# A change to a kernel

A Trainium2 kernel in raw Bass. Each change is traced through the code before it is run; then its result is given, and at the end why.

## The inputs

From the reference program:

~~~python
D_MODEL = 1024
BATCH = 1
SEQ = 256
DEPTH = 1
CHUNK = 64
D_MIX = D_MODEL
N_GROUPS = 4
GROUP_W = D_MIX // N_GROUPS
HEAD_DIM = 64
FOX_HEADS = GROUP_W // HEAD_DIM
FOX_DH = HEAD_DIM
Q_BLOCK = 128
FOX_BIAS_INIT = 2.0
GDN_HEADS = GROUP_W // HEAD_DIM
GDN_DK = HEAD_DIM
GDN_DV = HEAD_DIM
GDN_CONV = 4
HG_HEADS = GROUP_W // HEAD_DIM
HG_DK = HEAD_DIM
HG_DV = HEAD_DIM
HG_KW = HG_HEADS * HG_DK
GLA_HEADS = GROUP_W // HEAD_DIM
GLA_DV = HEAD_DIM
GLA_DK = HEAD_DIM // 2
GLA_KW = GLA_HEADS * GLA_DK
GLA_RANK = 16
GLA_NORM = 16.0
LA_BLOCK = 16
D_FF = ((8 * D_MODEL // 3 + 255) // 256) * 256
FFN_CONV = 3
EPS = 1e-6
IN_SIZES = (
    3 * GROUP_W, FOX_HEADS,
    3 * GROUP_W, GDN_HEADS, GDN_HEADS, GROUP_W,
    HG_KW, HG_KW, GROUP_W, GROUP_W,
    2 * GLA_KW, GROUP_W, GLA_RANK, GROUP_W,
)
IN_COLS = sum(IN_SIZES)
A_HEADS = 8
A_HEAD_DIM = 64
A_WIDTH = A_HEADS * A_HEAD_DIM
MOBA_BLOCK = 256
MOBA_TOPK = 3
MOBA_Q_CHUNK = 32
B_HEADS = 8
B_NOPE = 64
B_ROPE = 32
def setup_inputs(seed=0):
    out = dict(first_inputs(seed))
    for name, value in second_inputs(seed + 1).items():
        if name != "x":
            out[name + "_2"] = value
    return out
def setup_inputs(seed=0):
    import zlib
    import numpy as np
    out = dict(_drawn_inputs(seed))
    spreads = {}
    factors = {'fox_b_f': 19.006,
     'gla_b_gk': 4.737,
     'ffn_conv_b': 4.253,
     'mix_norm_g_2': 8.0,
     'q_norm_g_2': 8.0,
     'kv_norm_g_2': 8.0,
     'ffn_norm_g_2': 43.766,
     'final_norm_g_2': 7.497}
    for name, (base, spread) in spreads.items():
        noise = np.random.default_rng([zlib.crc32(name.encode()), seed]).standard_normal(out[name].shape)
        drawn = base * np.exp(spread * noise) if base else spread * noise
        out[name] = jnp.asarray(drawn.astype(out[name].dtype))
    for name, factor in factors.items():
        out[name] = (out[name] * factor).astype(out[name].dtype)
    return out
~~~

## The kernel

This version passes the check below. Parts that the changes do not touch are left out, as marked.

~~~python
import math
import numpy as np
import concourse.bass as bass
from concourse import mybir
F32 = mybir.dt.float32
I32 = mybir.dt.int32
U32 = mybir.dt.uint32
ALU = mybir.AluOpType
ACT = mybir.ActivationFunctionType
AX = mybir.AxisListType
DEBUG = ()
S = 256
D = 1024
DFF = 2816
EPS = 1e-6
BIG = 1e30
TWO_PI = 2.0 * math.pi
PI_A = 6.28125
PI_B = 0.00193500518798828125
PI_C = TWO_PI - PI_A - PI_B
ROUND = 12582912.0
SLOT = 2048
NSLOTS = 5
FIRST_COLS = [
    ("gdn_b", 4), ("gdn_a", 4), ("fox_f", 4), ("gla_gk", 16), ("hg_f", 256),
    ("hg_q", 256), ("gla_q", 128), ("gla_k", 128),
    ("hg_i", 256), ("gla_v", 256),
    ("fox_q", 256), ("fox_k", 256),
    ("fox_v", 256), ("gdn_z", 256),
    ("hg_g", 256), ("gla_g", 256),
]
FIRST_AT = {}
_o = 0
for _n, _w in FIRST_COLS:
    FIRST_AT[_n] = _o
    _o += _w
NP1 = _o
FIRST_GROUPS = [284, 512, 512, 512, 512, 512]
SECOND_GROUPS = [512] * 7 + [416]
NP2 = 4000
CONST_AT = {}
def constant_block():
# ... lines 43 to 45 left out
    def put(name, a):
        CONST_AT[name] = (sum(x.shape[1] for x in parts), a.shape[1])
        parts.append(np.ascontiguousarray(a, dtype=np.float32))
    put("ident", (p == f) * 1.0)
    put("tri", (p <= f) * 1.0)
    put("ones", np.ones((128, 128)))
    put("iota", np.tile(np.arange(128.0), (128, 1)))
    put("half", np.full((128, 16), -0.5))
    freq_a = np.float32(10000.0) ** (-np.arange(0, 64, 2, dtype=np.float32) / np.float32(64))
    freq_b = np.float32(10000.0) ** (-np.arange(0, 32, 2, dtype=np.float32) / np.float32(32))
    put("freq", np.tile(np.concatenate([freq_a, freq_b])[None, :], (128, 1)))
    causal = np.where(f <= p, 0.0, -BIG)
    put("causal", np.concatenate([causal, np.zeros((128, 128)), causal], 1))
    put("striu", (p > f) * 1.0)
    put("tri64", (p <= f) * (p // 64 == f // 64) * 1.0)
# ... lines 61 to 77 left out
CONSTS = constant_block()
NCONST = CONSTS.shape[1]
COLS = [("norm1", 8), ("norm2", 8), ("mix", 8), ("ffn", 8), ("qn", 2), ("kvn", 1), ("foxq", 1), ("foxk", 1),
        ("gconv", 24), ("fconv", 132), ("fbias", 44)]
COL_AT = {}
# ... lines 83 to 86 left out
NCOLS = _o
ROWS = [("foxo", 64), ("gdno", 64), ("hgo", 64), ("glao", 64), ("alog", 4), ("dtb", 4), ("foxb", 4), ("glab", 128)]
ROW_AT = {}
# ... lines 90 to 93 left out
NROWS = _o
def n_pieces(widths):
    return [(g, half, w) for g, w in enumerate(widths) for half in range(2)]
class Lane:
    def __init__(self, eng, sem):
        self.e = eng
        self.sem = sem
        self.n = 0
        self.past = {}
    def wait(self, *marks):
        for m in marks:
            if m is None:
                continue
            if type(m) is list:
                self.wait(*m)
                continue
            sem, value = m
            if self.past.get(id(sem), 0) < value:
                self.e.wait_ge(sem, value)
                self.past[id(sem)] = value
    def mark(self, ins):
        ins.then_inc(self.sem, 1)
        self.n += 1
        return (self.sem, self.n)
    def now(self):
        return (self.sem, self.n)
class Banks:
    def __init__(self, tensors, pe):
        self.free = [(t, None) for t in tensors]
        self.pe = pe
    def take(self):
        t, m = self.free.pop(0)
        self.pe.wait(m)
        return t
    def give(self, t, m):
        self.free.append((t, m))
class Ring:
    def __init__(self, lane, tensor, sems, loads):
        self.lane, self.tensor, self.sems, self.loads = lane, tensor, sems, loads
        self.issued = 0
        self.taken = 0
        self.freed = 0
        for _ in range(NSLOTS):
            self.issue(None)
    def issue(self, mark):
        if self.issued >= len(self.loads):
            return
        k = self.issued % NSLOTS
        src = self.loads[self.issued]
        self.lane.wait(mark)
        n = src.shape[1]
        self.lane.e.dma_start(self.tensor[:, k * SLOT:k * SLOT + n], src).then_inc(self.sems[k], 16)
        self.issued += 1
    def take(self):
        i = self.taken
        self.taken += 1
        k = i % NSLOTS
        n = self.loads[i].shape[1]
        return self.tensor[:, k * SLOT:k * SLOT + n], (self.sems[k], 16 * (i // NSLOTS + 1))
    def give(self, mark):
        self.freed += 1
        self.issue(mark)
class Arena:
    def __init__(self, tensor, size):
        self.t, self.size, self.at = tensor, size, 0
    def take(self, *shape):
        n = int(np.prod(shape))
        assert self.at + n <= self.size, (self.at, n, self.size)
        ap = self.t[:, self.at:self.at + n]
        self.at += n
        if len(shape) == 2:
            return ap.rearrange("p (a b) -> p a b", a=shape[0])
        if len(shape) == 3:
            return ap.rearrange("p (a b c) -> p a b c", a=shape[0], b=shape[1])
        return ap
    def reset(self):
        self.at = 0
def bc(ap, *shape):
    return ap.broadcast_to([ap.shape[0], *shape])
def program(nc, d, out, dbg):
    tensors = {}
    def sbuf(name, n, dt=F32):
        return nc.alloc_sbuf_tensor(name, [128, n], dt)
    V = Lane(nc.vector, nc.alloc_semaphore("vector_done"))
    A = Lane(nc.scalar, nc.alloc_semaphore("scalar_done"))
    P = Lane(nc.tensor, nc.alloc_semaphore("tensor_done"))
    G = Lane(nc.gpsimd, nc.alloc_semaphore("gpsimd_done"))
    Y = Lane(nc.sync, nc.alloc_semaphore("sync_done"))
    banks = Banks([nc.alloc_psum_tensor(f"bank{i}", [128, 512], F32) for i in range(8)], P)
    cst = sbuf("cst", NCONST)
    cols = sbuf("cols", NCOLS)
    rows = sbuf("rows", NROWS)
    X = sbuf("X", 2 * D)[:, :].rearrange("p (t n) -> p t n", t=2)
    HT = sbuf("HT", 2 * D)[:, :].rearrange("p (c n) -> p c n", c=8)
    ring_t = sbuf("ring", NSLOTS * SLOT)
    small = sbuf("small", 1024)
    tempo = Arena(small, 1024)
    ARENA = 33536
    arena = Arena(sbuf("arena", ARENA), ARENA)
    def K(name):
        a, n = CONST_AT[name]
        return cst[:, a:a + n]
    def C(name, i=0, n=1):
        a, _ = COL_AT[name]
        return cols[:, a + i:a + i + n]
    def R(name):
        a, n = ROW_AT[name]
        return rows[:, a:a + n]
    ident = K("ident")
    ones = K("ones")
    s_in = nc.alloc_semaphore("inputs_landed")
    s_x = nc.alloc_semaphore("x_landed")
    xin = d["x"].rearrange("b (t p) n -> p (b t) n", p=128)
    nc.scalar.dma_start(X[:, :, :], xin).then_inc(s_x, 16)
    nc.scalar.dma_start(cst[:, :], d["consts"]).then_inc(s_in, 16)
    nc.scalar.dma_start(cols[:, :], d["cols"]).then_inc(s_in, 16)
    nc.scalar.dma_start(rows[:, :], d["rows"]).then_inc(s_in, 16)
    in_mark = (s_in, 48)
    x_mark = (s_x, 16)
    loads = []
    def list_loads(flat, sizes):
        at = 0
        for n in sizes:
            loads.append(flat[at:at + 128 * n].rearrange("(p n) -> p n", p=128))
            at += 128 * n
    list_loads(d["w_in_t"], [2048] * 3)
    list_loads(d["w_in_n"], [4 * w for _, _, w in n_pieces(FIRST_GROUPS)])
    list_loads(d["w_out_n"], [2048] * 4)
    list_loads(d["w_up_t"], [2048] * 22)
    list_loads(d["w_down_n"], [2048] * 11)
    list_loads(d["w_in2_n"], [4 * w for _, _, w in n_pieces(SECOND_GROUPS)])
    list_loads(d["w_a_n"], [2048] * 2)
    list_loads(d["w_b_n"], [2048] * 2)
    list_loads(d["w_out2_n"], [2048] * 4)
    list_loads(d["w_query_t"], [2048] * 8)
    list_loads(d["sub_t"], [2048])
    for q in range(64):
        for name in ("expert_u", "expert_v"):
            loads.append(d[name][q])
    ring = Ring(Y, ring_t, [nc.alloc_semaphore(f"slot{i}_landed") for i in range(NSLOTS)], loads)
    for lane in (V, A, P, G):
        lane.wait(in_mark, x_mark)
    turn = [0]
    def copy_out(dst, src, after, scale=None):
        turn[0] += 1
        if turn[0] % 2:
            A.wait(after)
            if scale is None:
                return A.mark(nc.scalar.copy(dst, src))
            return A.mark(nc.scalar.activation(dst, src, ACT.Copy, scale=scale))
        V.wait(after)
        if scale is None:
            return V.mark(nc.vector.tensor_copy(dst, src))
        return V.mark(nc.vector.tensor_scalar(dst, src, scale, None, ALU.mult))
    def v(ins):
        return V.mark(ins)
    def a(ins):
        return A.mark(ins)
    nv, na, nt, ng = nc.vector, nc.scalar, nc.tensor, nc.gpsimd
    def power_mhalf(ap, after):
        n = ap.shape[-1]
        G.wait(after)
        return G.mark(ng.tensor_tensor(ap, ap, K("half")[:, 0:n], ALU.pow))
    def barrier():
        marks = [lane.now() for lane in (V, A, P, G)]
        for lane in (V, A, P, G):
            lane.wait(*marks)
        return marks
    def norm_to_T(src, src_mark, gain, dst):
        ss = tempo.take(2)
        junk = arena.take(2, D)
        xs = arena.take(2, D)
        for t in range(2):
            A.wait(src_mark)
            m = a(na.activation(junk[:, t, :], src[:, t, :], ACT.Square, accum_out=ss[:, t:t + 1]))
        V.wait(m)
        m = v(nv.tensor_scalar(ss, ss, 1.0 / D, EPS, ALU.mult, ALU.add))
        m = power_mhalf(ss, m)
        V.wait(m)
        marks = []
        for t in range(2):
            m = v(nv.tensor_scalar(xs[:, t, :], src[:, t, :], ss[:, t:t + 1], None, ALU.mult))
            for q in range(2):
                b = banks.take()
                P.wait(m)
                for i in range(4):
                    c = 4 * q + i
                    tr = nt.transpose(b[:, i * 128:(i + 1) * 128], xs[:, t, c * 128:(c + 1) * 128], ident)
                pm = P.mark(tr)
                got = []
                use_a = q == 0
                for i in range(4):
                    c = 4 * q + i
                    o_ap = dst[:, c, t * 128:(t + 1) * 128]
                    i_ap = b[:, i * 128:(i + 1) * 128]
                    if use_a:
                        A.wait(pm)
                        cm = a(na.activation(o_ap, i_ap, ACT.Copy, scale=C(gain, c)))
                    else:
                        V.wait(pm)
                        cm = v(nv.tensor_scalar(o_ap, i_ap, C(gain, c), None, ALU.mult))
                banks.give(b, cm)
                marks.append(cm)
        return marks
    def project_n(hT, h_marks, widths, sink, chunks=8, per=4):
        for g, w in enumerate(widths):
            pieces = []
# ... lines 301 to 303 left out
            for t in range(2):
                b = banks.take()
                P.wait(h_marks)
                for c in range(chunks):
                    ap, m = pieces[c // per]
# ... lines 309 to 316 left out
                yield
    def to_heads_T(srcs, after, dst, rows_n, scale=None):
        marks = []
        for k0 in range(0, len(srcs), 4):
# ... lines 321 to 331 left out
        return marks
    def head_rstd(src, n_heads, width, after, mean=True, scale=1.0, sq=None):
        if sq is None:
            sq = arena.take(2, n_heads * width)
        ss = tempo.take(2 * n_heads)
# ... lines 337 to 348 left out
    def heads(ap, w=64):
        return ap.rearrange("p t (h w) -> p t h w", w=w)
    def over(sc, w=64):
        return sc.unsqueeze(3).broadcast_to([128, sc.shape[1], sc.shape[2], w])
    def out_norm(o, o_mark, gain, dst, gate=None, gate_mark=None):
        V.wait(p1_marks)
        r, m = head_rstd(o, 4, 64, o_mark)
# ... lines 356 to 366 left out
        return m
    def attention(n_heads, qT, kT, vN, scale, o, bias=None, ready=None):
        sums = tempo.take(2 * n_heads)
        mx = tempo.take(2 * n_heads)
# ... lines 371 to 387 left out
            m = v(nv.scalar_tensor_tensor(out=sc[k], in0=b[:, 0:384], scalar=scale, in1=K("causal"),
                                          op0=ALU.mult, op1=ALU.add))
# ... lines 390 to 435 left out
    marks_out = []
    def run(*gens):
        live = list(gens)
        while live:
            for g in list(live):
                try:
                    next(g)
                except StopIteration:
                    live.remove(g)
    def soft_terms(dst, x, after):
        V.wait(after)
        m = v(nv.scalar_tensor_tensor(out=dst, in0=x, scalar=-1.0, in1=x, op0=ALU.mult, op1=ALU.min))
        A.wait(m)
        m = a(na.activation(dst, dst, ACT.Exp))
        A.wait(m)
        return a(na.activation(dst, dst, ACT.Ln, bias=1.0))
    def log_sigmoid(dst, x, after):
        m = soft_terms(dst, x, after)
        V.wait(m)
        return v(nv.scalar_tensor_tensor(out=dst, in0=x, scalar=0.0, in1=dst, op0=ALU.min, op1=ALU.subtract))
    h_marks = norm_to_T(X, x_mark, "norm1", HT)
# ... lines 457 to 463 left out
    MIX = HT.rearrange("p c n -> p (c n)").rearrange("p (t n) -> p t n", t=2)
    p1_marks = [None] * 6
    def cols_of(name):
        at = FIRST_AT[name]
        return P1[:, :, at:at + dict(FIRST_COLS)[name]]
# ... lines 469 to 471 left out
    def gdn_conv():
        cm = []
        for piece in range(3):
            ap, m = ring.take()
            w = ap.rearrange("p (c n) -> p c n", c=8)
            b = banks.take()
            P.wait(m, h_marks)
            for k in range(2):
                for c in range(8):
# ... lines 481 to 511 left out
    def first_projection():
        def sink(g, t, b, pm):
            at = sum(FIRST_GROUPS[:g])
            w = FIRST_GROUPS[g]
            m = copy_out(P1[:, t, at:at + w], b[:, 0:w], pm)
            banks.give(b, m)
            p1_marks[g] = (p1_marks[g] or []) + [m]
        yield from project_n(HT, h_marks, FIRST_GROUPS, sink)
# ... lines 520 to 523 left out
    def gdn():
# ... lines 525 to 528 left out
        qk_r, m1 = head_rstd(qkv[:, :, 0:512], 8, 64, state["qkv"], mean=False, sq=sq)
# ... lines 530 to 555 left out
        pm = P.mark(mm)
# ... lines 557 to 576 left out
        s_ko = tempo.take(2, 4)
        V.wait(m1, mb, em)
        m = v(nv.tensor_tensor(s_kb, qk_r[:, :, 4:8], beta, ALU.mult))
        v(nv.tensor_tensor(s_ko, qk_r[:, :, 4:8], ek, ALU.mult))
# ... lines 581 to 601 left out
        for src, dst, mm_ in ((kn, knT, mk), (kb, kbT, mk), (qn, qnT, mq), (qi, qiT, mq)):
# ... lines 603 to 606 left out
        for t in range(2):
# ... lines 608 to 623 left out
            AD = arena.take(4, 128)
            QK = arena.take(4, 128)
# ... lines 626 to 637 left out
        U = [arena.take(4, 128) for _ in range(2)]
        T = [arena.take(4, 128) for _ in range(2)]
        um, tmk = [None] * 2, [None] * 2
        om = [[None] * 6 for _ in range(2)]
        off_free = [[None] * 6 for _ in range(2)]
        def make_off(t, lev):
            AD, QK, m = tile[t]
            G.wait(m, off_free[t][lev - 2] if lev >= 2 else None)
            om[t][lev] = G.mark(ng.tensor_tensor(
                offs[t][lev % 2], AD, K(f"pair{lev}").unsqueeze(1).broadcast_to([128, 4, 128]), ALU.mult))
# ... lines 648 to 650 left out
        for t in range(2):
# ... lines 652 to 655 left out
            b = banks.take()
            P.wait(um[t])
            for h in range(4):
                tr = nt.transpose(b[:, h * 128:(h + 1) * 128], U[t][:, h, :], ident)
# ... lines 660 to 666 left out
        for lev in range(1, 6):
            for t in range(2):
# ... lines 669 to 680 left out
                b = banks.take()
                P.wait(ym, um[t])
                for h in range(4):
                    mm = nt.matmul(b[:, h * 128:(h + 1) * 128], Yb[t][:, h, :], U[t][:, h, :], start=True, stop=True)
# ... lines 685 to 702 left out
        wm, u_m = [], []
        for t in range(2):
            b = banks.take()
            P.wait(um[t], mg)
            for h in range(4):
                mm = nt.matmul(b[0:64, h * 128:(h + 1) * 128], kg[:, t, h * 64:(h + 1) * 64], U[t][:, h, :],
# ... lines 709 to 728 left out
        for j in range(4):
# ... lines 730 to 733 left out
            else:
                b = banks.take()
                P.wait(wm[t], s_m)
                for h in range(4):
                    mm = nt.matmul(b[:, h * 64:(h + 1) * 64], wT[t][0:64, h, :], now[0:64, h * 64:(h + 1) * 64],
# ... lines 739 to 799 left out
    def decayed(nb, qT, kT, t_marks, loga, l_mark, vN, v_mark, hm, done):
# ... lines 801 to 807 left out
        AT = [arena.take(4, 128) for _ in range(2)]
        E = [arena.take(nb, 256) for _ in range(2)]
        Q = [arena.take(nb, 256) for _ in range(2)]
# ... lines 811 to 825 left out
        for lev in range(8):
# ... lines 827 to 850 left out
            if lev < 7:
                for t in range(2):
                    b = banks.take()
                    P.wait(qm, half)
                    for h in range(4):
                        mm = nt.matmul(b[:, h * 128:(h + 1) * 128], Kl[k][:, h, t * 128:(t + 1) * 128],
# ... lines 857 to 863 left out
            else:
                XT = arena.take(4, 128)
                b = banks.take()
                P.wait(qm, half)
                for h in range(4):
                    mm = nt.matmul(b[:, h * 128:(h + 1) * 128], Kl[k][:, h, 0:128], Q[k][:, h // hpb, 128:256],
# ... lines 870 to 883 left out
        pm = P.mark(mm)
# ... lines 885 to 908 left out
        def done(o, m):
            state["mix2"] = out_norm(o, m, "hgo", MIX[:, :, 512:768], g, gm)
# ... lines 911 to 916 left out
        pm = P.mark(tr)
# ... lines 918 to 928 left out
        pm = P.mark(mm)
# ... lines 930 to 948 left out
        def done(o, m):
            state["mix3"] = out_norm(o, m, "glao", MIX[:, :, 768:1024], g, gm)
# ... lines 951 to 953 left out
        at = FIRST_AT["fox_q"]
# ... lines 955 to 990 left out
    s_gk = nc.alloc_semaphore("w_gk_landed")
    def fox_after_projection():
        yield from first
        yield from fox()
    barrier()
    arena.at = mixers_at
    run(gdn(), fox_after_projection())
    barrier()
    arena.at = mixers_at
# ... lines 1000 to 1016 left out
    x_marks = []
    def add_to_x(g, t, b, pm):
        V.wait(pm)
        m = v(nv.tensor_tensor(X[:, t, g * 512:(g + 1) * 512], X[:, t, g * 512:(g + 1) * 512], b[:, :], ALU.add))
        banks.give(b, m)
        x_marks.append(m)
    def dump(name, ap, marks):
        if name in dbg:
            s = nc.alloc_semaphore("dbg_" + name)
            A.wait(marks)
            nc.scalar.dma_start(dbg[name], ap).then_inc(s, 16)
            A.wait((s, 16))
# ... lines 1029 to 1031 left out
    MT = arena.take(8, 256)
# ... lines 1033 to 1037 left out
    h_marks = norm_to_T(X, x_marks, "norm2", HT)
# ... lines 1039 to 1046 left out
    for i in range(22):
        ap, m = ring.take()
        w = ap.rearrange("p (c n) -> p c n", c=8)
        b = banks.take()
        P.wait(m, h_marks)
        for k in range(2):
            for c in range(8):
                mm = nt.matmul(b[:, k * 256:(k + 1) * 256], w[:, c, k * 128:(k + 1) * 128], HT[:, c, :],
                               start=(c == 0), stop=(c == 7))
        pm = P.mark(mm)
# ... lines 1057 to 1090 left out
        pm = P.mark(mm)
# ... lines 1092 to 1094 left out
        for hf in range(2):
# ... lines 1096 to 1100 left out
    h_marks = norm_to_T(X, x_marks, "mix", HT)
# ... lines 1102 to 1107 left out
    s_pos = nc.alloc_semaphore("positions_landed")
# ... lines 1109 to 1126 left out
        for part in (PI_B, PI_C):
# ... lines 1128 to 1141 left out
    def sink2(g, t, b, pm):
        w = SECOND_GROUPS[g]
        m = copy_out(P2[:, t, g * 512:g * 512 + w], b[:, 0:w], pm)
        banks.give(b, m)
        p2_marks.append(m)
    def rope(t, buf, n_heads, stride, at, half, f0, after):
        x = buf[:, t, :].rearrange("p (h w) -> p h w", w=stride)
        x1 = x[:, :, at:at + half]
# ... lines 1150 to 1165 left out
    for _ in range(8):
# ... lines 1167 to 1180 left out
    def latent():
        cq, ckv = P2[:, :, 1536:1792], P2[:, :, 1792:1920]
        rq, m1 = head_rstd(cq, 1, 256, p2_marks[6:8])
        rk, m2 = head_rstd(ckv, 1, 128, p2_marks[6:8])
# ... lines 1185 to 1187 left out
        s_lat = nc.alloc_semaphore("latent_weights_landed")
        nc.gpsimd.dma_start(wq, d["w_q_n"].rearrange("(p n) -> p n", p=128)).then_inc(s_lat, 16)
        nc.gpsimd.dma_start(wkv, d["w_kv_n"].rearrange("(p n) -> p n", p=128)).then_inc(s_lat, 16)
        wqm = wkm = (s_lat, 32)
        V.wait(m1, m2)
        for t in range(2):
            v(nv.tensor_scalar(cq[:, t, :], cq[:, t, :], rq[:, t, :], None, ALU.mult))
# ... lines 1195 to 1211 left out
        QN = arena.take(2, 768)
        KV = arena.take(2, 1024)
        KF = arena.take(2, 768)
# ... lines 1215 to 1239 left out
        for t in range(2):
# ... lines 1241 to 1246 left out
            rm.append(G.mark(ng.tensor_copy(kf[:, :, 64:96], P2[:, t, 1920:1952].unsqueeze(1)
                                            .broadcast_to([128, 8, 32]))))
        yield
        A.wait(pm)
# ... lines 1251 to 1253 left out
        yield
        yield from attention(8, lambda h: qT[0:96, 2 * h:2 * h + 2, :].rearrange("p t n -> p (t n)"),
                             lambda h: kT[0:96, 2 * h:2 * h + 2, :].rearrange("p t n -> p (t n)"),
                             lambda h, t: KV[:, t, h * 128 + 64:(h + 1) * 128], 1.0 / math.sqrt(96.0), YB,
                             ready=[tm, kvm])
        state["yb"] = marks_out[-1]
    YA, YB = arena.take(2, 512), arena.take(2, 512)
    run(moba(), latent(), second)
    dump("ya", YA, state["ya"])
    dump("yb", YB, state["yb"])
    gates = P2[:, :, 1952:4000]
    A.wait(p2_marks)
    gm = a(na.activation(gates, gates, ACT.Sigmoid))
    barrier()
    yT = HT
    m = whole_T(YA, state["ya"], yT[:, 0:4, :], 4) + whole_T(YB, state["yb"], yT[:, 4:8, :], 4)
    merged = gates[:, :, 0:1024]
    mm_marks = []
    def sink_a(g, t, b, pm):
        V.wait(pm, gm)
        ap = gates[:, t, g * 512:(g + 1) * 512]
        m_ = v(nv.tensor_tensor(ap, ap, b[:, :], ALU.mult))
        banks.give(b, m_)
        mm_marks.append(m_)
    def sink_b(g, t, b, pm):
        V.wait(pm, gm)
        ap = gates[:, t, 1024 + g * 512:1024 + (g + 1) * 512]
        m_ = v(nv.tensor_tensor(ap, ap, b[:, :], ALU.mult))
        banks.give(b, m_)
        V.wait(m_, mm_marks)
        dst = gates[:, t, g * 512:(g + 1) * 512]
        mm_marks.append(v(nv.tensor_tensor(dst, dst, ap, ALU.add)))
    run(project_n(yT[:, 0:4, :], m, [512, 512], sink_a, chunks=4, per=4))
    run(project_n(yT[:, 4:8, :], m, [512, 512], sink_b, chunks=4, per=4))
    P_done = P.now()
    A.wait(P_done)
    V.wait(P_done)
    mT = whole_T(merged, mm_marks, HT, 8)
    x_marks.clear()
    run(project_n(HT, mT, [512, 512], add_to_x))
    barrier()
    arena.reset()
    tempo.reset()
    dump("x3", X, x_marks)
    h_marks = norm_to_T(X, x_marks, "ffn", HT)
    barrier()
    arena.reset()
    qT = arena.take(16, 256)
    q_marks = []
    for i in range(8):
        ap, m = ring.take()
        w = ap.rearrange("p (c n) -> p c n", c=8)
        b = banks.take()
        P.wait(m, h_marks)
        for k in range(2):
            for c in range(8):
                mm = nt.matmul(b[:, k * 256:(k + 1) * 256], w[:, c, k * 128:(k + 1) * 128], HT[:, c, :],
                               start=(c == 0), stop=(c == 7))
        pm = P.mark(mm)
        ring.give(pm)
        m = copy_out(qT[:, 2 * i:2 * i + 2, :], b[:, :].rearrange("p (k n) -> p k n", k=2), pm)
        banks.give(b, m)
        q_marks.append(m)
    ap, skm = ring.take()
    sk = ap.rearrange("p (b n) -> p b n", b=16)
    sl = [arena.take(16, 128) for _ in range(2)]
    s2 = [arena.take(128) for _ in range(2)]
    top = [arena.take(16, 16) for _ in range(2)]
    idx = [arena.take(16, 16) for _ in range(2)]
    idf = [arena.take(16, 16) for _ in range(2)]
    best = [arena.take(8, 16) for _ in range(2)]
    pos = [arena.take(8, 16) for _ in range(2)]
    cand = arena.take(8, 256)
    c2 = arena.take(256)
    pa = arena.take(2, 128)
    pf = arena.take(2, 128)
    eq = arena.take(128, 16)
    selidx = [arena.take(2, 128) for _ in range(2)]
    gate = [arena.take(8, 16) for _ in range(2)]
    gsum = arena.take(8)
    at0, _ = CONST_AT["pair0"]
    slotT = cst[:, at0:at0 + 768].rearrange("p (k n) -> p k n", k=3)
    s_marks = [[], []]
    for t in range(2):
        for q4 in range(4):
            b = banks.take()
            P.wait(q_marks, skm)
            for i in range(4):
                k = 4 * q4 + i
                mm = nt.matmul(b[:, i * 128:(i + 1) * 128], qT[:, k, t * 128:(t + 1) * 128], sk[:, k, :],
                               start=True, stop=True)
            pm = P.mark(mm)
            A.wait(pm)
            m = a(na.copy(sl[t][:, 4 * q4:4 * q4 + 4, :], b[:, :].rearrange("p (k n) -> p k n", k=4)))
            banks.give(b, m)
            s_marks[t].append(m)
    ring.give(pm)
    def top16(values, val, ix, spare):
        m_ = v(nv.max(val[:, 0:8], values))
        V.wait(m_)
        v(nv.max_index(ix[:, 0:8].bitcast(U32), val[:, 0:8], values))
        m_ = v(nv.match_replace(spare, val[:, 0:8], values, -3.0e38))
        V.wait(m_)
        m_ = v(nv.max(val[:, 8:16], spare))
        V.wait(m_)
        return v(nv.max_index(ix[:, 8:16].bitcast(U32), val[:, 8:16], spare))
    slot_marks = []
    for t in range(2):
        for k in range(16):
            V.wait(s_marks[t][k // 4])
            m = top16(sl[t][:, k, :], top[t][:, k, :], idx[t][:, k, :], s2[k % 2])
        V.wait(m)
        v(nv.tensor_copy(idf[t], idx[t].bitcast(U32)))
        tv = top[t].rearrange("p (h s) k -> p h s k", s=2)
        m = v(nv.tensor_tensor(cand.rearrange("p h (a b) -> p h a b", a=16),
                               tv[:, :, 0, :].unsqueeze(3).broadcast_to([128, 8, 16, 16]),
                               tv[:, :, 1, :].unsqueeze(2).broadcast_to([128, 8, 16, 16]), ALU.add))
        V.wait(m)
        for h in range(8):
            m = top16(cand[:, h, :], best[t][:, h, :], pos[t][:, h, :], c2)
        V.wait(m)
        pz = pos[t].rearrange("p h k -> p (h k)").bitcast(U32)
        v(nv.tensor_scalar(pa[:, 0, :].bitcast(U32), pz, 4, None, ALU.logical_shift_right))
        m = v(nv.tensor_scalar(pa[:, 1, :].bitcast(U32), pz, 15, None, ALU.bitwise_and))
        V.wait(m)
        m = v(nv.tensor_copy(pf, pa.bitcast(U32)))
        iv = idf[t].rearrange("p (h s) k -> p h s k", s=2)
        for s_ in range(2):
            V.wait(m)
            m = v(nv.tensor_tensor(eq, K("iota")[:, 0:16].unsqueeze(1).broadcast_to([128, 128, 16]),
                                   pf[:, s_, :].unsqueeze(2).broadcast_to([128, 128, 16]), ALU.is_equal))
            V.wait(m)
            eqh = eq.rearrange("p (h k) a -> p h k a", h=8)
            m = v(nv.tensor_tensor(eqh, eqh, iv[:, :, s_, :].unsqueeze(2).broadcast_to([128, 8, 16, 16]), ALU.mult))
            V.wait(m)
            m = v(nv.tensor_reduce(selidx[t][:, s_, :], eq, AX.X, ALU.add))
        m2 = v(nv.tensor_tensor(gate[t], best[t], best[t][:, :, 0:1].broadcast_to([128, 8, 16]), ALU.subtract))
        A.wait(m2)
        m2 = a(na.activation(gate[t], gate[t], ACT.Exp))
        V.wait(m2)
        m2 = v(nv.tensor_reduce(gsum, gate[t], AX.X, ALU.add))
        V.wait(m2)
        m2 = v(nv.reciprocal(gsum, gsum))
        V.wait(m2)
        m2 = v(nv.tensor_tensor(gate[t], gate[t], gsum.unsqueeze(2).broadcast_to([128, 8, 16]), ALU.mult))
        b = banks.take()
        P.wait(m, m2)
        nt.transpose(b[:, 0:128], selidx[t][:, 0, :], ident)
        nt.transpose(b[:, 128:256], selidx[t][:, 1, :], ident)
        tr = nt.transpose(b[:, 256:384], gate[t].rearrange("p h k -> p (h k)"), ident)
        pm = P.mark(tr)
        A.wait(pm)
        m = a(na.copy(slotT[:, :, t * 128:(t + 1) * 128], b[:, 0:384].rearrange("p (k n) -> p k n", k=3)))
        banks.give(b, m)
        slot_marks.append(m)
    barrier()
    arena.reset()
    GW = arena.take(128, 256)
    oh = [cst[:, at0 + 768 + k * 1024:at0 + 768 + (k + 1) * 1024].rearrange("p (s q n) -> p s q n", s=2, q=4)
          for k in range(1)] + [small[:, :].rearrange("p (s q n) -> p s q n", s=2, q=4)]
    oh_free = [None, None]
    gw_marks = []
    for q in range(64):
        k = q % 2
        t0 = 4 * q
        b = banks.take()
        V.wait(slot_marks, oh_free[k])
        for i in range(4):
            v(nv.tensor_scalar(oh[k][:, 0, i, :], K("iota"), slotT[:, 0, t0 + i:t0 + i + 1], None, ALU.is_equal))
            m = v(nv.tensor_scalar(oh[k][:, 1, i, :], K("iota"), slotT[:, 1, t0 + i:t0 + i + 1],
                                   slotT[:, 2, t0 + i:t0 + i + 1], ALU.is_equal, ALU.mult))
            P.wait(m)
            mm = nt.matmul(b[:, i * 128:(i + 1) * 128], oh[k][:, 0, i, :], oh[k][:, 1, i, :], start=True, stop=True)
        pm = P.mark(mm)
        oh_free[k] = pm
        A.wait(pm)
        m = a(na.copy(GW[:, :, t0:t0 + 4].rearrange("p j t -> p t j"), b[:, :].rearrange("p (t j) -> p t j", t=4)))
        banks.give(b, m)
        gw_marks.append(m)
    gw_done = gw_marks[-1]
    work = cst[:, at0 + 768:at0 + 1792].rearrange("p (k j n) -> p k j n", k=2, j=2)
    acc = [banks.take() for _ in range(4)]
    w_free = [oh_free[0], oh_free[0]]
    held = None
    def second_half(q, k, wm):
        ap, m_ = v_piece[q % 2]
        w_ = ap.rearrange("p (j n) -> p j n", j=2)
        P.wait(m_, wm)
        for j in range(2):
            for t_ in range(2):
                for hf in range(2):
                    mm_ = nt.matmul(acc[2 * t_ + hf][:, :], work[:, k, j, t_ * 128:(t_ + 1) * 128],
                                    w_[:, j, hf * 512:(hf + 1) * 512], start=(q == 0 and j == 0),
                                    stop=(q == 63 and j == 1))
        pm_ = P.mark(mm_)
        w_free[k] = pm_
        return pm_
    v_piece = [None, None]
    for q in range(64):
        k = q % 2
        ap, m = ring.take()
        v_piece[k] = ring.take()
        w = ap.rearrange("p (j c n) -> p j c n", j=2, c=8)
        b = banks.take()
        P.wait(m)
        for j in range(2):
            for c in range(8):
                mm = nt.matmul(b[:, j * 256:(j + 1) * 256], w[:, j, c, :], HT[:, c, :], start=(c == 0), stop=(c == 7))
        um_ = P.mark(mm)
        A.wait(um_, w_free[k])
        gm_ = a(na.activation(work[:, k], b[:, :].rearrange("p (j n) -> p j n", j=2), ACT.Gelu))
        banks.give(b, gm_)
        if held is not None:
            hm_ = second_half(*held)
            ring.give(held_u)
            ring.give(hm_)
        V.wait(gm_, gw_done)
        wm_ = v(nv.tensor_tensor(work[:, k], work[:, k], GW[:, 2 * q:2 * q + 2, :], ALU.mult))
        held = (q, k, wm_)
        held_u = um_
    pm = second_half(*held)
    fin = GW
    x_marks.clear()
    for t in range(2):
        for hf in range(2):
            add_to_x(hf, t, acc[2 * t + hf], pm)
    dump("x4", X, x_marks)
    gain = arena.t[:, 0:D]
    s_fg = nc.alloc_semaphore("final_gain_landed")
    A.wait(V.now())
    nc.scalar.dma_start(gain, d["final_g"]).then_inc(s_fg, 16)
    res = arena.t[:, D:3 * D].rearrange("p (t n) -> p t n", t=2)
    junk = arena.t[:, 3 * D:5 * D].rearrange("p (t n) -> p t n", t=2)
    tempo.reset()
    ss = slotT[:, 0, 0:2]
    A.wait(x_marks)
    for t in range(2):
        m = a(na.activation(junk[:, t, :], X[:, t, :], ACT.Square, accum_out=ss[:, t:t + 1]))
    V.wait(m)
    m = v(nv.tensor_scalar(ss, ss, 1.0 / D, EPS, ALU.mult, ALU.add))
    m = power_mhalf(ss, m)
    V.wait(m, (s_fg, 16))
    s_out = nc.alloc_semaphore("out_stored")
    for t in range(2):
        m = v(nv.scalar_tensor_tensor(out=res[:, t, :], in0=X[:, t, :], scalar=ss[:, t:t + 1], in1=gain,
                                      op0=ALU.mult, op1=ALU.mult))
        Y.wait(m)
        nc.sync.dma_start(out[0, t * 128:(t + 1) * 128, :], res[:, t, :]).then_inc(s_out, 16)
    Y.wait((s_out, 32))
def lay_n(w, widths, per=4):
    chunks = w.shape[0] // 128
    v = w.reshape(chunks, 128, -1)
    flat, at = [], 0
    for g in widths:
        for c0 in range(0, chunks, per):
            flat.append(v[c0:c0 + per, :, at:at + g].transpose(1, 0, 2).ravel())
        at += g
    return np.concatenate(flat)
def kernel(**inputs):
    from concourse import bacc
    from concourse.bass_utils import run_bass_kernel_spmd
    x = {k: np.asarray(v) for k, v in inputs.items()}
    f = x["w_in"][0]
    names = [("fox_q", 256), ("fox_k", 256), ("fox_v", 256), ("fox_f", 4), ("gdn_qkv", 768), ("gdn_b", 4),
             ("gdn_a", 4), ("gdn_z", 256), ("hg_q", 256), ("hg_f", 256), ("hg_i", 256), ("hg_g", 256),
             ("gla_q", 128), ("gla_k", 128), ("gla_v", 256), ("gla_gk", 16), ("gla_g", 256)]
    at, part = 0, {}
    for n, w in names:
        part[n] = f[:, at:at + w]
        at += w
    first_n = np.concatenate([part[n] for n, _ in FIRST_COLS], 1)
    def col(a, k):
        return np.ascontiguousarray(a.reshape(k, 128).T)
    def pad(a):
        return np.concatenate([a, np.zeros(128 - a.size, a.dtype)])[:, None]
# ... lines 1529 to 1541 left out
    arrays = {
# ... lines 1543 to 1545 left out
        "rows": np.tile(row[None, :], (128, 1)),
# ... lines 1547 to 1563 left out
        "final_g": np.tile(x["final_norm_g_2"][None, :], (128, 1)),
# ... lines 1565 to 1567 left out
    for name, arr in arrays.items():
        arr = np.ascontiguousarray(arr)
        sent[f"in_{name}"] = arr
        d[name] = nc.dram_tensor(f"in_{name}", arr.shape, mybir.dt.from_np(arr.dtype), kind="ExternalInput").ap()
    out = nc.dram_tensor("out_0", (1, S, D), F32, kind="ExternalOutput").ap()
    dbg = {n: nc.dram_tensor("dbg_" + n, (128, 2, w), F32, kind="ExternalOutput").ap() for n, w in DEBUG}
# ... lines 1574 to 1577 left out
~~~

## The check

Each version is built for the chip and then run in the instruction-level simulator with its race detector on. The run must end, and the outputs must be finite and agree with the reference within bounds. A version can fail by a data race, a semaphore race, a deadlock, NaN or inf, wrong values, a read of memory that it has not written, or a refusal by the build. The simulator fills memory that was never written with NaN and refuses most reads of bytes that still belong to an earlier tile.

## Change 1, to the kernel above

~~~diff
--- before.py
+++ after.py
@@ -3,6 +3,7 @@
 import concourse.bass as bass
 from concourse import mybir
 F32 = mybir.dt.float32
+F16 = mybir.dt.float16
 I32 = mybir.dt.int32
 U32 = mybir.dt.uint32
 ALU = mybir.AluOpType
@@ -21,6 +22,10 @@
 ROUND = 12582912.0
 SLOT = 2048
 NSLOTS = 5
+AHEAD = 10
+W_UP = 64.0
+X_UP = 16.0
+G_UP = 1024.0
 FIRST_COLS = [
     ("gdn_b", 4), ("gdn_a", 4), ("fox_f", 4), ("gla_gk", 16), ("hg_f", 256),
     ("hg_q", 256), ("gla_q", 128), ("gla_k", 128),
@@ -188,7 +193,7 @@
     ring_t = sbuf("ring", NSLOTS * SLOT)
     small = sbuf("small", 1024)
     tempo = Arena(small, 1024)
-    ARENA = 33536
+    ARENA = 33920
     arena = Arena(sbuf("arena", ARENA), ARENA)
     def K(name):
         a, n = CONST_AT[name]
@@ -227,9 +232,11 @@
     list_loads(d["w_out2_n"], [2048] * 4)
     list_loads(d["w_query_t"], [2048] * 8)
     list_loads(d["sub_t"], [2048])
+    loads.extend(d["expert_u"][q] for q in range(AHEAD))
     for q in range(64):
-        for name in ("expert_u", "expert_v"):
-            loads.append(d[name][q])
+        loads.append(d["expert_v"][q])
+        if q + AHEAD < 64:
+            loads.append(d["expert_u"][q + AHEAD])
     ring = Ring(Y, ring_t, [nc.alloc_semaphore(f"slot{i}_landed") for i in range(NSLOTS)], loads)
     for lane in (V, A, P, G):
         lane.wait(in_mark, x_mark)
@@ -1295,9 +1302,31 @@
     arena.reset()
     tempo.reset()
     dump("x3", X, x_marks)
+    Es = [arena.take(2, 256) for _ in range(AHEAD)]
+    xh, xl = (arena.take(1024).bitcast(F16).rearrange("p (c n) -> p c n", c=8) for _ in range(2))
+    slots16 = arena.take(512).bitcast(F16).rearrange("p (k n) -> p k n", k=4)
+    Wh = [arena.take(256).bitcast(F16).rearrange("p (j n) -> p j n", j=2) for _ in range(2)]
+    Wl = [arena.take(256).bitcast(F16).rearrange("p (j n) -> p j n", j=2) for _ in range(2)]
+    iota16 = arena.take(64).bitcast(F16)
+    shared_at = arena.at
     h_marks = norm_to_T(X, x_marks, "ffn", HT)
-    barrier()
-    arena.reset()
+    arena.at = shared_at
+    GW = [arena.take(32, 256)]
+    topk_at = arena.at
+    GW.append(arena.take(32, 256))
+    Uh, Ul, Vh, Vl = ([arena.take(1024).bitcast(F16) for _ in range(2)] for _ in range(4))
+    arena.at = topk_at
+    at0, _ = CONST_AT["causal"]
+    oh1 = [cst[:, at0 + 1024 * k:at0 + 1024 * (k + 1)].bitcast(F16).rearrange("p (t n) -> p t n", t=16)
+           for k in range(2)]
+    eq2 = cst[:, at0 + 2048:at0 + 2304].bitcast(F16).rearrange("p (t n) -> p t n", t=16)
+    oh2 = [small[:, 512 * k:512 * (k + 1)].bitcast(F16).rearrange("p (s t n) -> p s t n", s=2, t=16)
+           for k in range(2)]
+    V.wait(h_marks)
+    xhm = v(nv.tensor_scalar(xh, HT, X_UP, None, ALU.mult))
+    V.wait(xhm)
+    x_split = v(nv.scalar_tensor_tensor(out=xl, in0=HT, scalar=X_UP, in1=xh, op0=ALU.mult, op1=ALU.subtract))
+    iota_mark = v(nv.tensor_copy(iota16, K("iota")))
     qT = arena.take(16, 256)
     q_marks = []
     for i in range(8):
@@ -1331,8 +1360,6 @@
     selidx = [arena.take(2, 128) for _ in range(2)]
     gate = [arena.take(8, 16) for _ in range(2)]
     gsum = arena.take(8)
-    at0, _ = CONST_AT["pair0"]
-    slotT = cst[:, at0:at0 + 768].rearrange("p (k n) -> p k n", k=3)
     s_marks = [[], []]
     for t in range(2):
         for q4 in range(4):
@@ -1357,11 +1384,13 @@
         m_ = v(nv.max(val[:, 8:16], spare))
         V.wait(m_)
         return v(nv.max_index(ix[:, 8:16].bitcast(U32), val[:, 8:16], spare))
-    slot_marks = []
-    for t in range(2):
+    slot_marks = [None, None]
+    def retrieve(t):
         for k in range(16):
             V.wait(s_marks[t][k // 4])
             m = top16(sl[t][:, k, :], top[t][:, k, :], idx[t][:, k, :], s2[k % 2])
+            if k % 2:
+                yield
         V.wait(m)
         v(nv.tensor_copy(idf[t], idx[t].bitcast(U32)))
         tv = top[t].rearrange("p (h s) k -> p h s k", s=2)
@@ -1369,8 +1398,13 @@
                                tv[:, :, 0, :].unsqueeze(3).broadcast_to([128, 8, 16, 16]),
                                tv[:, :, 1, :].unsqueeze(2).broadcast_to([128, 8, 16, 16]), ALU.add))
         V.wait(m)
+        yield
         for h in range(8):
             m = top16(cand[:, h, :], best[t][:, h, :], pos[t][:, h, :], c2)
+            yield
+        m2 = v(nv.tensor_tensor(gate[t], best[t], best[t][:, :, 0:1].broadcast_to([128, 8, 16]), ALU.subtract))
+        A.wait(m2)
+        m2 = a(na.activation(gate[t], gate[t], ACT.Exp))
         V.wait(m)
         pz = pos[t].rearrange("p h k -> p (h k)").bitcast(U32)
         v(nv.tensor_scalar(pa[:, 0, :].bitcast(U32), pz, 4, None, ALU.logical_shift_right))
@@ -1387,9 +1421,7 @@
             m = v(nv.tensor_tensor(eqh, eqh, iv[:, :, s_, :].unsqueeze(2).broadcast_to([128, 8, 16, 16]), ALU.mult))
             V.wait(m)
             m = v(nv.tensor_reduce(selidx[t][:, s_, :], eq, AX.X, ALU.add))
-        m2 = v(nv.tensor_tensor(gate[t], best[t], best[t][:, :, 0:1].broadcast_to([128, 8, 16]), ALU.subtract))
-        A.wait(m2)
-        m2 = a(na.activation(gate[t], gate[t], ACT.Exp))
+            yield
         V.wait(m2)
         m2 = v(nv.tensor_reduce(gsum, gate[t], AX.X, ALU.add))
         V.wait(m2)
@@ -1401,82 +1433,158 @@
         nt.transpose(b[:, 0:128], selidx[t][:, 0, :], ident)
         nt.transpose(b[:, 128:256], selidx[t][:, 1, :], ident)
         tr = nt.transpose(b[:, 256:384], gate[t].rearrange("p h k -> p (h k)"), ident)
-        pm = P.mark(tr)
-        A.wait(pm)
-        m = a(na.copy(slotT[:, :, t * 128:(t + 1) * 128], b[:, 0:384].rearrange("p (k n) -> p k n", k=3)))
+        pm_ = P.mark(tr)
+        sl_ = slice(t * 128, (t + 1) * 128)
+        V.wait(pm_)
+        v(nv.tensor_copy(slots16[:, 0:2, sl_], b[:, 0:256].rearrange("p (k n) -> p k n", k=2)))
+        m = v(nv.tensor_scalar(slots16[:, 2, sl_], b[:, 256:384], G_UP, None, ALU.mult))
+        V.wait(m)
+        m = v(nv.scalar_tensor_tensor(out=slots16[:, 3, sl_], in0=b[:, 256:384], scalar=G_UP,
+                                      in1=slots16[:, 2, sl_], op0=ALU.mult, op1=ALU.subtract))
         banks.give(b, m)
-        slot_marks.append(m)
+        slot_marks[t] = m
+        yield
+    oh_free = [None, None]
+    gw_marks = [[], []]
+    w_marks = {}
+    def weigh(Q, s, on_vector=False):
+        k = s % 2
+        t0 = 16 * s
+        i1 = slots16[:, 0, t0:t0 + 16]
+        i2 = slots16[:, 1, t0:t0 + 16]
+        n_iota = iota16.unsqueeze(1).broadcast_to([128, 16, 128])
+        lane, eng = (V, nv) if on_vector else (G, ng)
+        lane.wait(slot_marks[s // 8], oh_free[k], iota_mark)
+        m1 = lane.mark(eng.tensor_tensor(oh1[k], n_iota, i1.unsqueeze(2).broadcast_to([128, 16, 128]), ALU.is_equal))
+        V.wait(slot_marks[s // 8], oh_free[k])
+        m = v(nv.tensor_tensor(eq2, iota16[:, 32 * Q:32 * Q + 32].unsqueeze(1).broadcast_to([128, 16, 32]),
+                               i2.unsqueeze(2).broadcast_to([128, 16, 32]), ALU.is_equal))
+        V.wait(m)
+        for part in range(2):
+            m = v(nv.tensor_tensor(oh2[k][:, part], eq2, slots16[:, 2 + part, t0:t0 + 16].unsqueeze(2)
+                                   .broadcast_to([128, 16, 32]), ALU.mult))
+        yield
+        b = banks.take()
+        P.wait(m1, m)
+        for i in range(16):
+            for part in range(2):
+                mm_ = nt.matmul(b[:, i * 32:(i + 1) * 32], oh1[k][:, i, :], oh2[k][:, part, i, :],
+                                start=(part == 0), stop=(part == 1))
+        pm_ = P.mark(mm_)
+        oh_free[k] = pm_
+        A.wait(pm_, w_marks.get(16 * Q - 17))
+        m = a(na.activation(GW[Q % 2][:, :, t0:t0 + 16], b[:, :].rearrange("p (t j) -> p j t", t=16),
+                            ACT.Copy, scale=1.0 / G_UP))
+        banks.give(b, m)
+        if s == 0:
+            gw_marks[Q % 2] = []
+        gw_marks[Q % 2].append(m)
+        yield
+    def gelu(q, b, um, scale):
+        e = Es[q % AHEAD]
+        A.wait(um, w_marks.get(q - AHEAD))
+        m = a(na.activation(e, b[:, :].rearrange("p (j n) -> p j n", j=2), ACT.Gelu, scale=scale))
+        banks.give(b, m)
+        return m
+    e_marks = {}
+    def look_ahead(qs):
+        for q in qs:
+            ap, m = ring.take()
+            w = ap.rearrange("p (j c n) -> p j c n", j=2, c=8)
+            b = banks.take()
+            P.wait(m)
+            for j in range(2):
+                for c in range(8):
+                    mm_ = nt.matmul(b[:, j * 256:(j + 1) * 256], w[:, j, c, :], HT[:, c, :],
+                                    start=(c == 0), stop=(c == 7))
+            um = P.mark(mm_)
+            ring.give(um)
+            e_marks[q] = gelu(q, b, um, 1.0)
+            yield
+            yield
+            yield
+    def all_of(*gens):
+        for g in gens:
+            yield from g
+    run(retrieve(0), look_ahead(range(0, AHEAD // 2)))
+    run(retrieve(1), all_of(*(weigh(0, s) for s in range(8))), look_ahead(range(AHEAD // 2, AHEAD)))
+    run(all_of(*(weigh(0, s, s % 2 == 1) for s in range(8, 16))))
     barrier()
-    arena.reset()
-    GW = arena.take(128, 256)
-    oh = [cst[:, at0 + 768 + k * 1024:at0 + 768 + (k + 1) * 1024].rearrange("p (s q n) -> p s q n", s=2, q=4)
-          for k in range(1)] + [small[:, :].rearrange("p (s q n) -> p s q n", s=2, q=4)]
-    oh_free = [None, None]
-    gw_marks = []
+    acc = [banks.take() for _ in range(4)]
+    u_free, v_free, wb_free = [None, None], [None, None], [None, None]
+    u_split, v_split, w_split = {}, {}, {}
+    def split(ap, mark, hi, lo, free):
+        A.wait(mark, free)
+        m_ = a(na.activation(hi, ap, ACT.Copy, scale=W_UP))
+        V.wait(m_, free)
+        return v(nv.scalar_tensor_tensor(out=lo, in0=ap, scalar=W_UP, in1=hi, op0=ALU.mult, op1=ALU.subtract))
+    def prepare(n):
+        k = n % 2
+        ap, m_ = ring.take()
+        v_split[n] = split(ap, m_, Vh[k], Vl[k], v_free[k])
+        ring.give(v_split[n])
+        if n + AHEAD < 64:
+            ap, m_ = ring.take()
+            u_split[n] = split(ap, m_, Uh[k], Ul[k], u_free[k])
+            ring.give(u_split[n])
+        e = Es[n % AHEAD]
+        Q = n // 16
+        G.wait(e_marks[n], gw_marks[Q % 2])
+        m_ = G.mark(ng.tensor_tensor(e, e, GW[Q % 2][:, 2 * (n % 16):2 * (n % 16) + 2, :], ALU.mult))
+        A.wait(m_, wb_free[k])
+        hm = a(na.copy(Wh[k], e))
+        V.wait(hm, wb_free[k])
+        w_marks[n] = v(nv.tensor_tensor(Wl[k], e, Wh[k], ALU.subtract))
+    prepare(0)
     for q in range(64):
         k = q % 2
-        t0 = 4 * q
-        b = banks.take()
-        V.wait(slot_marks, oh_free[k])
-        for i in range(4):
-            v(nv.tensor_scalar(oh[k][:, 0, i, :], K("iota"), slotT[:, 0, t0 + i:t0 + i + 1], None, ALU.is_equal))
-            m = v(nv.tensor_scalar(oh[k][:, 1, i, :], K("iota"), slotT[:, 1, t0 + i:t0 + i + 1],
-                                   slotT[:, 2, t0 + i:t0 + i + 1], ALU.is_equal, ALU.mult))
-            P.wait(m)
-            mm = nt.matmul(b[:, i * 128:(i + 1) * 128], oh[k][:, 0, i, :], oh[k][:, 1, i, :], start=True, stop=True)
-        pm = P.mark(mm)
-        oh_free[k] = pm
-        A.wait(pm)
-        m = a(na.copy(GW[:, :, t0:t0 + 4].rearrange("p j t -> p t j"), b[:, :].rearrange("p (t j) -> p t j", t=4)))
-        banks.give(b, m)
-        gw_marks.append(m)
-    gw_done = gw_marks[-1]
-    work = cst[:, at0 + 768:at0 + 1792].rearrange("p (k j n) -> p k j n", k=2, j=2)
-    acc = [banks.take() for _ in range(4)]
-    w_free = [oh_free[0], oh_free[0]]
-    held = None
-    def second_half(q, k, wm):
-        ap, m_ = v_piece[q % 2]
-        w_ = ap.rearrange("p (j n) -> p j n", j=2)
-        P.wait(m_, wm)
+        Q = q // 16
+        weighing = weigh(Q + 1, q % 16) if Q < 3 else None
+        if weighing:
+            next(weighing)
+        if q + 1 < 64 and (q + 1) % 16:
+            prepare(q + 1)
+        if q + AHEAD < 64:
+            b = banks.take()
+            P.wait(u_split[q])
+            w_h = Uh[k].rearrange("p (j c n) -> p j c n", j=2, c=8)
+            w_l = Ul[k].rearrange("p (j c n) -> p j c n", j=2, c=8)
+            for j in range(2):
+                o_ = b[:, j * 256:(j + 1) * 256]
+                for c in range(8):
+                    nt.matmul(o_, w_h[:, j, c, :], xh[:, c, :], start=(c == 0), stop=False)
+                    nt.matmul(o_, w_h[:, j, c, :], xl[:, c, :], start=False, stop=False)
+                    mm = nt.matmul(o_, w_l[:, j, c, :], xh[:, c, :], start=False, stop=(c == 7))
+            um = P.mark(mm)
+            u_free[k] = um
+            e_marks[q + AHEAD] = gelu(q + AHEAD, b, um, 1.0 / (W_UP * X_UP))
+        P.wait(v_split[q], w_marks[q])
+        w_h = Vh[k].rearrange("p (j n) -> p j n", j=2)
+        w_l = Vl[k].rearrange("p (j n) -> p j n", j=2)
         for j in range(2):
             for t_ in range(2):
                 for hf in range(2):
-                    mm_ = nt.matmul(acc[2 * t_ + hf][:, :], work[:, k, j, t_ * 128:(t_ + 1) * 128],
-                                    w_[:, j, hf * 512:(hf + 1) * 512], start=(q == 0 and j == 0),
-                                    stop=(q == 63 and j == 1))
-        pm_ = P.mark(mm_)
-        w_free[k] = pm_
-        return pm_
-    v_piece = [None, None]
-    for q in range(64):
-        k = q % 2
-        ap, m = ring.take()
-        v_piece[k] = ring.take()
-        w = ap.rearrange("p (j c n) -> p j c n", j=2, c=8)
-        b = banks.take()
-        P.wait(m)
-        for j in range(2):
-            for c in range(8):
-                mm = nt.matmul(b[:, j * 256:(j + 1) * 256], w[:, j, c, :], HT[:, c, :], start=(c == 0), stop=(c == 7))
-        um_ = P.mark(mm)
-        A.wait(um_, w_free[k])
-        gm_ = a(na.activation(work[:, k], b[:, :].rearrange("p (j n) -> p j n", j=2), ACT.Gelu))
-        banks.give(b, gm_)
-        if held is not None:
-            hm_ = second_half(*held)
-            ring.give(held_u)
-            ring.give(hm_)
-        V.wait(gm_, gw_done)
-        wm_ = v(nv.tensor_tensor(work[:, k], work[:, k], GW[:, 2 * q:2 * q + 2, :], ALU.mult))
-        held = (q, k, wm_)
-        held_u = um_
-    pm = second_half(*held)
-    fin = GW
+                    o_ = acc[2 * t_ + hf][:, :]
+                    cs = slice(hf * 512, (hf + 1) * 512)
+                    ts_ = slice(t_ * 128, (t_ + 1) * 128)
+                    nt.matmul(o_, Wh[k][:, j, ts_], w_h[:, j, cs], start=(q == 0 and j == 0), stop=False)
+                    nt.matmul(o_, Wh[k][:, j, ts_], w_l[:, j, cs], start=False, stop=False)
+                    mm = nt.matmul(o_, Wl[k][:, j, ts_], w_h[:, j, cs], start=False, stop=(q == 63 and j == 1))
+        pm = P.mark(mm)
+        v_free[k] = pm
+        wb_free[k] = pm
+        if weighing:
+            run(weighing)
+        if q + 1 < 64 and (q + 1) % 16 == 0:
+            prepare(q + 1)
     x_marks.clear()
     for t in range(2):
         for hf in range(2):
-            add_to_x(hf, t, acc[2 * t + hf], pm)
+            V.wait(pm)
+            xs_ = X[:, t, hf * 512:(hf + 1) * 512]
+            m = v(nv.scalar_tensor_tensor(out=xs_, in0=acc[2 * t + hf][:, :], scalar=1.0 / W_UP, in1=xs_,
+                                          op0=ALU.mult, op1=ALU.add))
+            x_marks.append(m)
     dump("x4", X, x_marks)
     gain = arena.t[:, 0:D]
     s_fg = nc.alloc_semaphore("final_gain_landed")
@@ -1485,7 +1593,7 @@
     res = arena.t[:, D:3 * D].rearrange("p (t n) -> p t n", t=2)
     junk = arena.t[:, 3 * D:5 * D].rearrange("p (t n) -> p t n", t=2)
     tempo.reset()
-    ss = slotT[:, 0, 0:2]
+    ss = K("half")[:, 14:16]
     A.wait(x_marks)
     for t in range(2):
         m = a(na.activation(junk[:, t, :], X[:, t, :], ACT.Square, accum_out=ss[:, t:t + 1]))
~~~

### Trace

1. The diff in order.
 - `F16`, `AHEAD = 10` and three scale factors are added; `ARENA` goes from 33536 to 33920 floats.
 - The load list becomes u0..u9, then v_q, u_{q+10}.
 - New arena layout: `Es`, `xh`, `xl`, `slots16`, `Wh`, `Wl`, `iota16`, two `GW`, and `Uh`..`Vl` over the top-k scratch. The barrier after the norm goes.
 - `oh1` and `eq2` lie in `cst` from "causal"; `oh2` lies in `small`.
 - `retrieve` becomes a generator, the Exp moves earlier, and `slots16` replaces `slotT`.
 - `weigh`, `gelu`, `look_ahead`, `split`, `prepare` and a new 64-trip loop with float16 pairs are added.
 - The final add scales by 1/64; `ss` moves to `K("half")[:, 14:16]`.

2. Arena sums in floats. `Es` 5120, `xh`/`xl` to 7168, `slots16` to 7680, `Wh`/`Wl` to 8704, `iota16` to 8768. GW[0] ends at 16960, GW[1] at 25152, the eight 1024 pieces at 33344. Top-k from 16960: `qT` 21056, `sl` 25152, `s2` 25408, `top`/`idx`/`idf` 26944, `best`/`pos` 27456, `cand` 29504, `c2` 29760, `pa`/`pf` 30272, `eq` 32320, `selidx` 32832, `gate` 33088, `gsum` 33096. Both stay under 33920.

3. Does SBUF hold 1536 more bytes per partition? Printed tensors: X 2048, HT 2048, ring 10240, small 1024, arena 33920, cols 237, rows 396, together 49913 floats. `NCONST` is partly left out (constant_block). The old `work` slice ended at pair0+1792, and pair0 is at least 1216, so `NCONST` is at least 3008. That minimum gives 52921 floats, 211684 bytes, against the about 208 KiB the Trainium skill's SBUF page calls usable. Only about 1,100 bytes of margin show, and the exact total cannot be formed. This stays a risk, not a finding.

4. Does `oh1` overwrite a live constant? "causal" starts at 128*4+16+48 = 576, so the region is 576..2880, inside 3008. Ident, iota and half lie below 576. Attention and the pair masks finished before the barrier that precedes the ffn norm. The `half` columns 14:16 are 526 and 527; in the tail `power_mhalf` reads columns 0:2. Closed.

5. The removed barrier: GW[0] covers the norm's junk/xs at 8768..12864. ScalarE writes GW[0] only after `A.wait(pm_, ...)` on a matmul later than the transposes that read xs, and PE completes matmuls in program order. Top-k scratch starts at 16960, away from xs. `oh2` covers the norm's `ss` in `small`; VectorE, its last reader, is covered by `V.wait(h_marks)`. Closed.

6. Float16 sizes: 1024 floats give 2048 halves = 8*256 = 2*8*128 = 16*128; `eq2` 512 = 16*32; `oh2[k]` 1024 = 2*16*32; `slots16` 1024 = 4*256. All match. Matmuls pair float16 with float16 into fp32 PSUM. GpSimd touches only SBUF (`oh1`, `e`, `GW`).

7. Ring order. `look_ahead` takes u0..u9. `prepare(0)` takes v0 then u10, `prepare(1)` v1 then u11, `prepare(53)` v53 then u63, and `prepare(54)` only v54. The list agrees, each take is followed by its give, and `sub_t` is given before `look_ahead` starts. Reuse mark: `v_split`, a VectorE mark that itself waited for ScalarE's read. Closed.

8. The moved gate subtraction precedes `V.wait(m)`. Is `best` stale? Inside `top16`, `m_ = v(nv.max(val[:, 8:16], spare))` is followed by `V.wait(m_)` before the last `max_index`, so all of `best` has landed; only `pos` is pending. `m2` from Exp survives to `V.wait(m2)` before the reduce. The shared scratch of t=0 and t=1 is safe: the two `run` calls are sequential, and `retrieve(0)` reaches `V.wait(pm_)` on transposes that waited for `m` and `m2`.

9. `slots16`: after `V.wait(pm_)`, the copy, the scaled high part, `V.wait(m)`, then the residue; one PSUM input each. The mark covers all VectorE counts before it. `slot_marks[0]` exists before `weigh(0, 0)`, and `[1]` before s=8. Indices to 127 and gates to 1024 fit float16.

10. `weigh` s=0,1,2: k=0,1,0. At s=2 `oh_free[0]` holds s=0's PE mark, waited by both the writer of `oh1` and V. `eq2` is single; within one `weigh`, `V.wait(m)` stands between the write and its reads. Each i starts a 32-column group and closes it before the next start clears bits: data of earlier columns stays, as the PSUM page says.

11. GW reuse: at Q=2 ScalarE waits for `w_marks[15]`, set in `prepare(15)` at q=14; at Q=3 for `w_marks[31]`. That VectorE mark waits on ScalarE's copy, which waits on GpSimd's read. Q=1 writes over top-k scratch only after the barrier. `prepare(16)` runs after `weigh(1, 15)`, so all 16 marks are in the list. Column 2*(n%16)+j of group Q is 2n+j, the old index.

12. `Es`: `gelu(q+10)` waits `w_marks[q]`; slot q%10 is free. `e_marks[10]` comes at trip 0, long before `prepare(10)` at trip 9. `Uh`/`Vh`/`Wh[k]` rewritten by `prepare(q+1)` wait on marks of trip q-1. Trip 63 has no U matmul, `weigh` or `prepare`. `x_split` has no own wait on P, but `u_split` is a later count on VectorE's semaphore. Closed.

13. Deadlock? Every wait names a mark already created in program order, and the ring frees each slot before more than five are needed, so no cycle forms. Banks: four held for `acc`, four rotate, each given before the next yield.

14. Accumulation and values. Each `acc` owns a bank; start is only at q=0, j=0, first term. U scale 1/(64*16) and output scale 1/64 undo the factors. High and low parts drop only lo*lo. `xh` at gain about 44 and a few sigma stays in the thousands, under 65504; `Wh` stays unscaled, and exact input spreads are not shown.

15. Tail: gain, res and junk cover `Es` 0..5120. `A.wait(V.now())` follows the last VectorE add, which waited for the last PE mark, after all `Es` readers. Closed.

16. No fault is met. The riskiest access is GW being rewritten beside readers, closed by `A.wait(pm_, w_marks.get(16 * Q - 17))`. Residual doubt is the SBUF total with `NCONST` unseen, and float16 range. The forecast is a pass.

Verdict before the run: it passes the check (chance of passing: 84 in 100).

### Result

The version was refused by the build.

~~~text
AssertionError: tensor_tensor on nc.gpsimd: is_equal with in0 dt.float16, in1 dt.float16 and out dt.float16 has no Pool-engine datapath: with a floating-point out the Pool engine runs only pow, or add, subtract and mult on floating-point inputs (neuron-cc: NCC_IBIR766 "the Pool engine only supports pow/add/subtract/mult for float TensorTensor", or NCC_IXCG966 / NCC_IXCG083 when in0 is a 32- or 64-bit integer); use nc.vector.tensor_tensor
  line 1510, in program: run(retrieve(1), all_of(*(weigh(0, s) for s in range(8))), look_ahead(range(AHEAD // 2, AHEAD)))
  line 449, in run: next(g)
  line 1508, in all_of: yield from g
  line 1458, in weigh: m1 = lane.mark(eng.tensor_tensor(oh1[k], n_iota, i1.unsqueeze(2).broadcast_to([128, 16, 128]), ALU.is_equal))
~~~

## Why change 1 failed

Another version passed the same check. Against the failing version (the hunks that bear on the fault; one other is left out):

~~~diff
--- before.py
+++ after.py
@@ -1308,6 +1308,7 @@
     Wh = [arena.take(256).bitcast(F16).rearrange("p (j n) -> p j n", j=2) for _ in range(2)]
     Wl = [arena.take(256).bitcast(F16).rearrange("p (j n) -> p j n", j=2) for _ in range(2)]
     iota16 = arena.take(64).bitcast(F16)
+    slotf = arena.take(256)
     shared_at = arena.at
     h_marks = norm_to_T(X, x_marks, "ffn", HT)
     arena.at = shared_at
@@ -1436,6 +1437,7 @@
         pm_ = P.mark(tr)
         sl_ = slice(t * 128, (t + 1) * 128)
         V.wait(pm_)
+        v(nv.tensor_copy(slotf[:, sl_], b[:, 0:128]))
         v(nv.tensor_copy(slots16[:, 0:2, sl_], b[:, 0:256].rearrange("p (k n) -> p k n", k=2)))
         m = v(nv.tensor_scalar(slots16[:, 2, sl_], b[:, 256:384], G_UP, None, ALU.mult))
         V.wait(m)
@@ -1445,24 +1447,24 @@
         slot_marks[t] = m
         yield
     oh_free = [None, None]
+    eq2_free = [None]
     gw_marks = [[], []]
     w_marks = {}
-    def weigh(Q, s, on_vector=False):
+    def weigh(Q, s):
         k = s % 2
         t0 = 16 * s
-        i1 = slots16[:, 0, t0:t0 + 16]
         i2 = slots16[:, 1, t0:t0 + 16]
-        n_iota = iota16.unsqueeze(1).broadcast_to([128, 16, 128])
-        lane, eng = (V, nv) if on_vector else (G, ng)
-        lane.wait(slot_marks[s // 8], oh_free[k], iota_mark)
-        m1 = lane.mark(eng.tensor_tensor(oh1[k], n_iota, i1.unsqueeze(2).broadcast_to([128, 16, 128]), ALU.is_equal))
-        V.wait(slot_marks[s // 8], oh_free[k])
+        V.wait(slot_marks[s // 8], oh_free[k], iota_mark)
+        for i in range(16):
+            m1 = v(nv.tensor_scalar(oh1[k][:, i, :], iota16, slotf[:, t0 + i:t0 + i + 1], None, ALU.is_equal))
+        V.wait(eq2_free[0])
         m = v(nv.tensor_tensor(eq2, iota16[:, 32 * Q:32 * Q + 32].unsqueeze(1).broadcast_to([128, 16, 32]),
                                i2.unsqueeze(2).broadcast_to([128, 16, 32]), ALU.is_equal))
         V.wait(m)
         for part in range(2):
             m = v(nv.tensor_tensor(oh2[k][:, part], eq2, slots16[:, 2 + part, t0:t0 + 16].unsqueeze(2)
                                    .broadcast_to([128, 16, 32]), ALU.mult))
+        eq2_free[0] = m
         yield
         b = banks.take()
         P.wait(m1, m)
@@ -1508,7 +1510,7 @@
             yield from g
     run(retrieve(0), look_ahead(range(0, AHEAD // 2)))
     run(retrieve(1), all_of(*(weigh(0, s) for s in range(8))), look_ahead(range(AHEAD // 2, AHEAD)))
-    run(all_of(*(weigh(0, s, s % 2 == 1) for s in range(8, 16))))
+    run(all_of(*(weigh(0, s) for s in range(8, 16))))
     barrier()
     acc = [banks.take() for _ in range(4)]
     u_free, v_free, wb_free = [None, None], [None, None], [None, None]
~~~

The build stops at the first `next(g)` on `weigh(0, 0)`. With `on_vector=False`, `lane, eng = (V, nv) if on_vector else (G, ng)` picks GpSimd, and `eng.tensor_tensor(oh1[k], n_iota, ..., ALU.is_equal)` asks it for a float16 comparison: `oh1`, `iota16` and `slots16` are all bitcast to `F16`. The deciding rule comes from the message: with a floating-point output, the Pool engine's `tensor_tensor` runs only pow, or add, subtract and mult on floating-point inputs. `is_equal` is none of these, so the assertion fires while the instruction is being created.

The other GpSimd `tensor_tensor` uses printed, `ALU.pow` in `power_mhalf` and `ALU.mult` in `make_off` and `prepare`, lie inside that list.

In the repair, `weigh` loses its engine choice and builds `oh1` with sixteen `nv.tensor_scalar(..., ALU.is_equal)` calls, each taking its index as a [P, 1] scalar from the new fp32 `slotf`. The `slotf` allocation and copy serve that form; the calls without the third argument follow from the changed signature. This removes the illegal instruction rather than hiding it. The added `eq2_free` wait only makes VectorE wait for its own last reads of `eq2`; it does not bear on the refusal. One hunk of the passing version is not printed.

On a chip. The build refuses this version, so no program exists and nothing reaches a chip.

The trace in hindsight. Step 6 went wrong. It closed with "GpSimd touches only SBUF (`oh1`, `e`, `GW`)", checking memory and sizes but never whether the engine has the operation. Step 10 then followed `oh1`'s semaphores and took the instruction itself as legal. The printed line showed what to check, though the rule itself appears only in the message: `eng` is `ng` by default, the op is `ALU.is_equal`, and all operands are `F16`. The only GpSimd `tensor_tensor` ops printed in the passing kernel are pow and mult, so a comparison there was new and called for its own check.

Step 12's conclusion on `x_split` holds: VectorE is a strict FIFO and these marks count up on one semaphore, so the later `u_split` count covers it; the `barrier()` before `acc` also makes TensorE wait for `V.now()`, which lies past `x_split`. Step 14 estimates `xh` from the gain's size without a proven bound; the other version's pass shows only that this input fits float16. The SBUF doubt in steps 3 and 16 was not the fault: the passing version takes 256 more floats of the arena, and no printed hunk changes `ARENA`.

To carry over. When a change puts an elementwise instruction on GpSimd, check the ALU operation together with its input and output dtypes, not only its memory and ordering. By this message a float-output `tensor_tensor` there is limited to pow, add, subtract and mult.
